# A change to a kernel

A Trainium2 kernel in raw Bass. Each change is traced through the code before it is run; then its result is given, and at the end why.

## The inputs

From the reference program:

~~~python
D_MODEL = 1024
BATCH = 1
SEQ = 256
DEPTH = 1
MOBA_HEADS = 8
MOBA_HEAD_DIM = 64
MOBA_BLOCK = 256
MOBA_TOPK = 3
MOBA_Q_CHUNK = 64
RG_WIDTH = D_MODEL
RG_BLOCKS = 16
RG_BLOCK_DIM = RG_WIDTH // RG_BLOCKS
RG_CONV = 4
RG_C = 8.0
RG_A_MIN = 0.9
RG_A_MAX = 0.999
DIFF_HEADS = 4
DIFF_HEAD_DIM = 64
DIFF_Q_BLOCK = 128
D_FF = 2816
FFN_CONV = 3
N_BRANCHES = 3
RMS_EPS = 1e-6
MOBA_WIDTH = MOBA_HEADS * MOBA_HEAD_DIM
DIFF_QK_WIDTH = DIFF_HEADS * 2 * DIFF_HEAD_DIM
DIFF_V_WIDTH = DIFF_HEADS * 2 * DIFF_HEAD_DIM
IN_WIDTHS = (MOBA_WIDTH, MOBA_WIDTH, MOBA_WIDTH, DIFF_QK_WIDTH, DIFF_QK_WIDTH, DIFF_V_WIDTH, RG_WIDTH, RG_WIDTH, N_BRANCHES * D_MODEL)
IN_COLS = sum(IN_WIDTHS)
_first_inputs = first_inputs
_narrow_inputs = first_inputs
DEPTH_2 = 2
POOL_WINDOWS = (2, 4, 8, 16)
N_POOL_GROUPS = 4
POOL_GROUP_DIM = D_MODEL // 16
POOL_WIDTH = N_POOL_GROUPS * POOL_GROUP_DIM
HEAD_DIM = 64
N_Q_HEADS = D_MODEL // 128
N_KV_HEADS = 2
GROUP = N_Q_HEADS // N_KV_HEADS
def setup_inputs(seed=0):
    out = dict(first_inputs(seed))
    for name, value in second_inputs(seed + 1).items():
        if name != "x":
            out[name + "_2"] = value
    return out
def setup_inputs(seed=0):
    import zlib
    import numpy as np
    out = dict(_drawn_inputs(seed))
    spreads = {}
    factors = {'pool_scale_2': 3.643, 'attn_sinks_2': 8.0}
    for name, (base, spread) in spreads.items():
        noise = np.random.default_rng([zlib.crc32(name.encode()), seed]).standard_normal(out[name].shape)
        drawn = base * np.exp(spread * noise) if base else spread * noise
        out[name] = jnp.asarray(drawn.astype(out[name].dtype))
    for name, factor in factors.items():
        out[name] = (out[name] * factor).astype(out[name].dtype)
    return out
~~~

## The kernel

This version passes the check below. Parts that the changes do not touch are left out, as marked.

~~~python
import math
from contextlib import ExitStack
import numpy as np
import concourse.bass as bass
from concourse import mybir
P = 128
S = 256
DM = 1024
KT = DM // P
HD = 64
FF = 2816
FT = FF // P
UPT = 2 * FT
NQT = S // P
LAYERS2 = 2
MOBA_H, DIFF_H = 8, 4
ALPHA = (2 * LAYERS2) ** 0.25
RMS_EPS, LN_EPS = 1e-6, 1e-5
LAM_INIT = 0.8 - 0.6 * math.exp(-0.3 * 0)
MASKED = -1e30
RING = 3
WIN1, MERGE1 = 64, 16
WIN2, MERGE2 = 38, 8
DOWN_PARTS = (8, 7, 7)
DOWN = KT * len(DOWN_PARTS)
def unit_table():
    units, start = [], {}
    def phase(name, array, tiles, parts):
        start[name] = len(units)
        for t in range(tiles):
            at = 0
            for n in parts:
                units.append((array, t, at, n))
                at += n
    phase("win1", "w_win1", WIN1, (8,))
    phase("merge1", "w_merge1", KT, (8, 8))
    phase("wout1", "w_out1", KT, (8,))
    phase("up1", "w_up1", UPT, (8,))
    phase("down1", "w_down1", KT, DOWN_PARTS)
    for l in range(LAYERS2):
        phase(f"win2{l}", f"w_win2{l}", WIN2, (8,))
        phase(f"merge2{l}", f"w_merge2{l}", KT, (8,))
        phase(f"wout2{l}", f"w_out2{l}", KT, (8,))
        phase(f"up2{l}", f"w_up2{l}", UPT, (8,))
        phase(f"down2{l}", f"w_down2{l}", KT, DOWN_PARTS)
    return units, start
UNITS, START = unit_table()
FFNS = ("1", "20", "21")
COLS = {}
def _columns():
    at = 0
    for name, n in [("norm_mix_g", KT), ("b_gate", 3 * KT), ("rg_conv", 5 * KT), ("rg_b_a", KT), ("rg_b_x", KT),
                    ("rg_lambda", KT), ("subln_g", 1), ("norm_ffn_g", KT), ("ffn_1", 4 * UPT), ("final_g", KT)]:
        COLS[name] = at
        at += n
    for l in range(LAYERS2):
        for name, n in [("pool_scale", 2), ("conv", 6), ("ln1_g", KT), ("ln1_b", KT), ("ffn_2", 3 * UPT),
                        ("ln2_g", KT), ("ln2_b", KT), ("sinks", 8)]:
            COLS[f"{name}{l}"] = at
            at += n
    COLS["lq1"], COLS["lk1"], COLS["lq2"], COLS["lk2"] = (at + HD * i for i in range(4))
    return at + 4 * HD
NCOLS = _columns()
CONST = {"ident": 0, "swap": P, "alibi": 2 * P, "slide": 5 * P, "count": 8 * P, "freq": 8 * P + 2 * S}
NCONST = CONST["freq"] + 1
def constants():
    c = np.zeros((P, NCONST), np.float32)
    c[:, 0:P] = np.eye(P)
    q, k = np.arange(P)[:, None], np.arange(P)[None, :]
    diag = np.where(k <= q, (k - q) * 8.0, MASKED)
    c[:, CONST["alibi"]:CONST["alibi"] + 3 * P] = np.concatenate([diag, (k - q - P) * 8.0, diag], 1)
    own = np.where(k <= q, 0.0, MASKED)
    c[:, CONST["slide"]:CONST["slide"] + 3 * P] = np.concatenate([own, np.where(k > q, 0.0, MASKED), own], 1)
    t = np.arange(S)
    for g, w in enumerate((2, 4, 8, 16)):
        col = CONST["count"] + (g // 2) * S
        c[(g % 2) * 64:(g % 2) * 64 + 64, col:col + S] = 1.0 / np.minimum(t + 1, w)
    half = 8
    for head in (0, 64):
        for i in range(half):
            c[head + half + i, CONST["swap"] + head + i] = -1.0
            c[head + i, CONST["swap"] + head + half + i] = 1.0
            f = np.float32(500000.0) ** (-np.float32(2 * i) / np.float32(16))
            for j in (i, half + i):
                c[head + j, CONST["freq"]] = f
    return c
def schedule():
    slots = {}
    def at(n, *step):
        slots.setdefault(n, []).append(step)
    b = START["win1"]
    for half in range(NQT):
        at(b + 12 + half, "turn_v", 0, half)
    for j in range(MOBA_H):
        at(b + 13 + j, "scores", j)
        at(b + 15 + j, "weights", j)
        at(b + 16 + j, "values", j)
    for half in range(NQT):
        at(b + 25 + half, "turn_v", 1, half)
    for j in range(2 * DIFF_H):
        at(b + 26 + j, "scores", MOBA_H + j)
        if j % 2:
            at(b + 28 + j, "weights", MOBA_H + j // 2)
            at(b + 29 + j, "values", MOBA_H + j // 2)
    for t in range(KT):
        at(b + 40 + t, "rg_gates", t)
    at(b + 38, "diff_stats",)
    at(b + 39, "diff_norm",)
    for t in range(KT):
        at(b + 41 + t, "rg_recip", t)
    at(b + 48, "rg_gelu",)
    at(b + 49, "rg_roots",)
    for t in range(KT):
        at(b + 50 + t, "rg_input", t)
        at(b + 51 + t, "rg_scan", t)
        at(b + 52 + t, "rg_split", t)
    for l in range(LAYERS2):
        b = START[f"win2{l}"]
        at(b + 2, "rope", l, 0)
        at(b + 3, "turn_v2", l)
        for i in range(4):
            at(b + 4 + i, "rope", l, 1 + i)
        for j in range(8):
            g = 16 + 8 * l + j
            at(b + 9 + 2 * j, "scores", g)
            at(b + 11 + 2 * j, "weights", MOBA_H + DIFF_H + 8 * l + j)
            at(b + 12 + 2 * j, "values", MOBA_H + DIFF_H + 8 * l + j)
        at(b + 14, "pool_sums", l)
        at(b + 24, "pool_mix", l)
        for t in range(2):
            at(b + 26 + t, "gated_conv", l, t)
    b = START["win1"]
    for i, name in enumerate(("prepare_scalars", "prepare_turns", "prepare_angles", "prepare_sines", "prepare_series",
                              "prepare_sum", "prepare_softplus", "prepare_cosines")):
        at(b + 1 + i, name)
    order = ("rg_split", "rg_scan", "turn_v", "turn_v2", "rope", "weights", "scores", "values")
    for steps in slots.values():
        steps.sort(key=lambda s: order.index(s[0]) if s[0] in order else len(order))
    return slots
SLOTS = schedule()
def build(nc, args, out):
    f32, r32, i32 = mybir.dt.float32, mybir.dt.float32r, mybir.dt.int32
    ALU, ACT = mybir.AluOpType, mybir.ActivationFunctionType
    ctx = ExitStack()
    with ctx:
        def sb(name, shape, dt=f32, stack=ctx):
            return stack.enter_context(nc.sbuf_tensor(name, shape, dt))
        def sem(name):
            return ctx.enter_context(nc.semaphore(name))
        raw = sb("raw", [P, RING, 8 * P])
        whi = sb("whi", [P, RING, 8 * P], r32)
        wlo = sb("wlo", [P, RING, 8 * P], r32)
        xhi = sb("xhi", [P, KT, S], r32)
        xlo = sb("xlo", [P, KT, S], r32)
        yhi = sb("yhi", [P, 16, S], r32)
        ylo = sb("ylo", [P, 16, S], r32)
        x = sb("x", [P, KT, S])
        rgw = sb("rgw", [P, 2 * KT, P])
        poolw = sb("poolw", [P, 2 * LAYERS2, P])
        const = sb("const", [P, NCONST])
        ones = sb("ones", [P, P])
        ipos = sb("ipos", [P, S], i32)
        soft = sb("soft", [P, 5, KT])
        lamdot = sb("lamdot", [P, HD])
        vec = sb("vec", [P, NCOLS])
        prob = sb("prob", [P, 4, 3 * P])
        probT = sb("probT", [P, 2, 3 * P])
        table = sb("table", [P, 2, 3 * P])
        rope_cs = sb("rope_cs", [P, 2, S])
        tmp = sb("tmp", [P, 4, S])
        acc = sb("acc", [P, 2, S])
        stats = sb("stats", [P, 10])
        small = sb("small", [P, 96])
        with ExitStack() as one:
            u1 = sb("u1", [P, 72, S], stack=one)
        with ExitStack() as two:
            u2 = sb("u2", [P, 44, S], stack=two)
        fhi = sb("fhi", [P, FT, S], r32)
        flo = sb("flo", [P, FT, S], r32)
        dev = sb("dev", [P, KT, S])
        ugate = sb("ugate", [P, 3, S])
        uval = sb("uval", [P, 3, S])
        fprod = sb("fprod", [P, 3, S])
        mean_rows = fprod[:, 2, :]
        diag = fprod[:, 0:2, :]
        pads = sb("pads", [P, 4, 2, 16 + S])
        zpad = sb("zpad", [P, 2, 2 + S])
        QA, KA, VA, QC, KC, VC, XR, RGATE, GATE1 = 0, 4, 8, 12, 16, 20, 24, 32, 40
        va = u1[:, 64:68, :].rearrange("p a s -> p (a s)").rearrange("p (h n) -> p h n", h=2)
        vc = u1[:, 68:72, :].rearrange("p a s -> p (a s)").rearrange("p (h n) -> p h n", h=2)
        K2, V2, Q2, XC, GB, GC, GATE2, VT2 = 0, 1, 2, 8, 10, 12, 14, 38
        NEGM, ROWSUM, RECIP, SINK = 0, 8, 16, 24
        LAMS, NLAM, G08, HBA, HBX, SP2 = 32, 37, 38, 40, 48, 56
        HBG = 64
        DEVIATION, INVERSE, NMEAN, MEAN2, VAR = 0, 2, 4, 6, 8
        def statistic(c, n=2):
            return stats[:, c:c + n]
        def col(name, i=0, n=1):
            a = COLS[name] + i
            return vec[:, a:a + n]
        def cst(name, n):
            return const[:, CONST[name]:CONST[name] + n]
        ident, swap = cst("ident", P), cst("swap", P)
        bank = [ctx.enter_context(nc.psum_tensor(f"bank{i}", [P, 512], f32)) for i in range(8)]
        unit_bank = bank[0:3]
        ps_score, ps_turn, ps_out, ps_stat, ps_misc = bank[3:8]
        square_sums, dev_sums, shift_sum = ps_misc[:, 0:2], ps_score[:, 0:2], ps_stat[:, 0:S]
        spread_inverse, spread_mean = ps_out[:, 0:S], ps_turn[:, 0:S]
        load_vec, load_const, load_rg, load_pos, load_ident = (
            sem(n) for n in ("load_vec", "load_const", "load_rg", "load_pos", "load_ident"))
        load_x = [sem(f"load_x{i}") for i in range(KT // 2)]
        arrived = [sem(f"arrived{i}") for i in range(RING)]
        split_hi, split_lo = sem("split_hi"), sem("split_lo")
        unit_done = sem("unit_done")
        ones_set = sem("ones_set")
        dve_chain, act_chain, pool_chain = sem("dve_chain"), sem("act_chain"), sem("pool_chain")
        scored, logits, expd, weighted, turned, turn_read, valued, out_hi, out_read = (
            sem(n) for n in ("scored", "logits", "expd", "weighted", "turned", "turn_read", "valued", "out_hi", "out_read"))
        tabled = sem("tabled")
        vt_turned, vt_read = sem("vt_turned"), sem("vt_read")
        misc_done, misc_read = sem("misc_done"), sem("misc_read")
        squared, dve_squared, summed, rooted, inverted, spread = (
            sem(n) for n in ("squared", "dve_squared", "summed", "rooted", "inverted", "spread"))
        normed_dve, normed_act, x_hi, x_lo, x_lo_pool = (sem(n) for n in ("normed_dve", "normed_act", "x_hi", "x_lo", "x_lo_pool"))
        res_new = sem("res_new")
        shift_ready, centred, dev_squared, scaled = (sem(n) for n in ("shift_ready", "centred", "dev_squared", "scaled"))
        added_q, added_d = sem("added_q"), sem("added_d")
        dev_summed, mean_ready, mean_spread, mean_copied, var_ready, recentred, recentred_dve, mean_squared = (
            sem(n) for n in ("dev_summed", "mean_ready", "mean_spread", "mean_copied", "var_ready", "recentred", "recentred_dve", "mean_squared"))
        rg_tanh, rg_in, rg_root, rg_hidden, rg_hi, rg_lo, rg_gelu = (
            sem(n) for n in ("rg_tanh", "rg_in", "rg_root", "rg_hidden", "rg_hi", "rg_lo", "rg_gelu"))
        rg_recip, rg_driven, rg_state = sem("rg_recip"), sem("rg_driven"), sem("rg_state")
        conv_start, tap1, conv_done = sem("conv_start"), sem("tap1"), sem("conv_done")
        gelued, product, f_hi, f_lo = sem("gelued"), sem("product"), sem("f_hi"), sem("f_lo")
        branch_read, merged, m_hi, m_lo = sem("branch_read"), sem("merged"), sem("m_hi"), sem("m_lo")
        diff_sq, diff_sum, diff_root, diff_y, diff_hi, diff_lo = (
            sem(n) for n in ("diff_sq", "diff_sum", "diff_root", "diff_y", "diff_hi", "diff_lo"))
        copied = sem("copied")
        angles, sines, roped, lam_exp, prep = sem("angles"), sem("sines"), sem("roped"), sem("lam_exp"), sem("prep")
        pooled, pool_y, pool_hi, pool_lo = sem("pooled"), sem("pool_y"), sem("pool_hi"), sem("pool_lo")
        gconv, gconv_hi, gconv_lo = sem("gconv"), sem("gconv_hi"), sem("gconv_lo")
        stored = sem("stored")
        block = ctx.enter_context(nc.Block())
        def wait(eng, s, base, it=0, per=0):
            if isinstance(it, int):
                if base + it * per > 0:
                    eng.wait_ge(s, base + it * per)
            else:
                eng.wait_ge(s, it * per + base)
        def repeat(eng, name, count, per, body, peel_first=False):
            rounds = count // per
            lo, hi = (1 if peel_first else 0), rounds - 1
            n0 = START[name]
            for i in range(lo * per):
                body(n0 + i, i, 0)
            if hi > lo:
                with eng.Fori(lo, hi) as it:
                    for i in range(per):
                        body(n0 + i, i, it)
            for i in range(hi * per, count):
                body(n0 + i, i, 0)
        def head(j):
            if j < 8:
                return u1, QA + j // 2, KA + j // 2, 64 * (j % 2), 64 * (j % 2), j + 1
            if j < 16:
                h, m = (j - 8) // 2, (j - 8) % 2
                return u1, QC + h, KC + h, 64 * m, 64 * m, 2 * (h + 1)
            i = (j - 16) % 8
            return u2, Q2 + i // 2, K2, 64 * (i % 2), 64 * (i % 2), None
        def score_heads(w):
            if w < 8:
                return [w]
            if w < 12:
                return [8 + 2 * (w - 8), 9 + 2 * (w - 8)]
            return [16 + w - 12]
        def weight_job(j):
            return j if j < 8 else 8 + (j - 8) // 2 if j < 16 else 12 + j - 16
        def outs_before(w):
            return w // 2 if w < 8 else 4 + w - 8 if w < 12 else 8 + (w - 12) // 2
        def tile(ten, t, it=0, per=0):
            return ten[:, t:t + 1, :] if isinstance(it, int) else ten[:, bass.ds(it * per + t, 1), :]
        def tap(cols, width, k, i, it):
            a = COLS[cols] + width * i + k
            return vec[:, a:a + 1] if isinstance(it, int) else vec[:, bass.ds(it * (6 * width) + a, 1)]
        def as_tile(ap):
            return ap.rearrange("p (o s) -> p o s", o=1)
        MISC = {}
        for n in sorted(SLOTS):
            for step in SLOTS[n]:
                if step[0] in ("turn_v", "turn_v2", "rg_gates", "rope", "pool_mix", "diff_stats"):
                    MISC[step] = len(MISC)
        FREE, RESULT, counts = [], {}, {}
        def results(name, n, s):
            RESULT.setdefault(name, len(FREE))
            for _ in range(n):
                counts[s.name] = counts.get(s.name, 0) + 1
                FREE.append((s, counts[s.name]))
        results("win1", 24, copied)
        results("win1", KT, conv_done)
        results("win1", 4 * KT, copied)
        results("merge1", MERGE1, branch_read)
        results("wout1", KT, res_new)
        results("up1", UPT, conv_done)
        results("down1", KT, res_new)
        for l in range(LAYERS2):
            results(f"win2{l}", WIN2, copied)
            results(f"merge2{l}", MERGE2, branch_read)
            results(f"wout2{l}", KT, res_new)
            results(f"up2{l}", UPT, conv_done)
            results(f"down2{l}", KT, res_new)
        def bank_of(r):
            return unit_bank[r % 3]
        def down_bank(name, t):
            return unit_bank[(RESULT[name] + t % 2) % 3]
        def copies_before(l):
            return 7 * KT + WIN2 * l
        BRANCH_BASE = {0: 0, KT: MERGE1, 2 * KT: MERGE1 + MERGE2}
        def branch_bank(r, which, t):
            return unit_bank[r % 3][:, which * S:(which + 1) * S] if which < 2 else (ps_stat, ps_misc)[t % 2][:, S:2 * S]
        def branch_part(base, t, branch):
            if branch == 0:
                return merged_tile(base, t)
            return tmp[:, 2 * (t % 2) + branch - 1, :]
        def merged_tile(base, t):
            return u1[:, XR + t, :] if base == 0 else u2[:, 42 + t % 2, :]
        def gate_tile(l, branch, t):
            return u1[:, GATE1 + branch * KT + t, :] if l is None else u2[:, GATE2 + branch * KT + t, :]
        NORMS = ("mix", "ffn", "final", "ln10", "ln20", "ln11", "ln21")
        XHI = {n: KT * i for i, n in enumerate(NORMS)}
        SUM = {n: i + 1 for i, n in enumerate(NORMS)}
        SQ = {"mix": 0, "ffn": KT // 2, "final": KT // 2 + KT}
        ACCQ = {n: (KT - 2) * i for i, n in enumerate(NORMS)}
        LNI = {"ln10": 0, "ln20": 1, "ln11": 2, "ln21": 3}
        RES = {"ffn": 0, "final": KT, "ln10": 2 * KT, "ln20": 3 * KT, "ln11": 4 * KT, "ln21": 5 * KT}
        POOL_LOW = (4, 6)
        DVE_MOVES = 3
        NORMED, LOW, tally = {}, {}, {}
        def tell(s):
            tally[s.name] = tally.get(s.name, 0) + 1
            return s, tally[s.name]
        def dve_affine(which, t):
            return which not in LNI or (t in (2, 5) if which == NORMS[-1] else t % 2 == 1)
        for n in NORMS:
            for t in range(KT):
                NORMED[n, t] = tell(normed_dve if dve_affine(n, t) else normed_act)
                LOW[n, t] = tell(x_lo_pool if t in POOL_LOW else x_lo)
        def square_place(t, it):
            return as_tile(tmp[:, t % (4 if isinstance(it, int) else 2), :])
        @block.sync
        def _(sp):
            for i in range(KT // 2):
                sp.dma_start(x[:, 2 * i:2 * i + 2, :], args["x"][:, 2 * i:2 * i + 2, :]).then_inc(load_x[i], 16)
            sp.dma_start(ident, args["const"][:, 0:P]).then_inc(load_ident, 16)
            sp.dma_start(vec[:], args["vec"]).then_inc(load_vec, 16)
            def load(n, it=0, per=0):
                array, t, first, blocks = UNITS[n]
                wait(sp, split_lo, n - RING + 1, it, per)
                tiles = per // len(DOWN_PARTS) if array.startswith("w_down") else per
                src = args[array][t:t + 1] if isinstance(it, int) else args[array][bass.ds(it * tiles + t, 1)]
                sp.dma_start(raw[:, n % RING, 0:blocks * P], src[:, :, first * P:(first + blocks) * P].rearrange(
                    "o p n -> (o p) n")).then_inc(arrived[n % RING], 16)
            def loads(name, count, per):
                repeat(sp, name, count, per, lambda n, i, it: load(n, it, per))
            for n in range(RING):
                load(n)
            sp.dma_start(const[:, P:], args["const"][:, P:]).then_inc(load_const, 16)
            sp.dma_start(ipos[:], args["positions"]).then_inc(load_pos, 16)
            sp.dma_start(rgw[:], args["rg_w"]).then_inc(load_rg, 16)
            sp.dma_start(poolw[:], args["pool_w"]).then_inc(load_rg, 16)
            for n in range(RING, WIN1 + MERGE1):
                load(n)
            loads("wout1", KT, 3)
            loads("up1", UPT, 6)
            loads("down1", DOWN, 6)
            for l in range(LAYERS2):
                for n in range(START[f"win2{l}"], START[f"merge2{l}"]):
                    load(n)
                loads(f"merge2{l}", MERGE2, 3)
                loads(f"wout2{l}", KT, 3)
                loads(f"up2{l}", UPT, 6)
                loads(f"down2{l}", DOWN, 6)
            for t in range(KT):
                sp.wait_ge(*NORMED["ln21", t])
                sp.dma_start(out[:, t, :], x[:, t, :]).then_inc(stored, 16)
            sp.wait_ge(stored, 16 * KT)
        @block.gpsimd
        def _(pool):
            count = [0]
            def link(ins):
                count[0] += 1
                ins.then_inc(pool_chain, 1)
                pool.wait_ge(pool_chain, count[0])
            pool.memset(ones[:], 1.0).then_inc(ones_set, 1)
            def step_scores(j):
                slope = head(j)[5]
                if slope is None:
                    return
                if j == 0:
                    pool.wait_ge(load_const, 16)
                wait(pool, logits, j - 1)
                pool.tensor_scalar(table[:, j % 2, :], cst("alibi", 3 * P), 2.0 ** -slope, None, ALU.mult).then_inc(tabled, 1)
# ... lines 402 to 417 left out
            def step_rg_input(t):
                pool.wait_ge(rg_recip, t + 1)
                pool.wait_ge(rg_in, t + 1)
                pool.wait_ge(rg_root, 1)
                xr = u1[:, XR + t, :]
                link(pool.tensor_tensor(xr, xr, u1[:, KC + t, :], ALU.mult))
                link(pool.tensor_tensor(xr, xr, u1[:, VA + t, :], ALU.mult))
                pool.tensor_scalar(u1[:, QA + t, :], u1[:, KC + t, :], 2.0, -1.0, ALU.mult, ALU.add).then_inc(rg_driven, 1)
            def step_rg_scan(t):
                pool.wait_ge(rg_state, t + 1)
                pool.wait_ge(rg_gelu, 1)
                pool.tensor_tensor(u1[:, XR + t, :], u1[:, VA + t, :], u1[:, RGATE + t, :], ALU.mult).then_inc(rg_hidden, 1)
            STEPS = {"scores": step_scores, "pool_sums": step_pool_sums, "rg_input": step_rg_input, "rg_scan": step_rg_scan}
            def steps(n):
                for name, *a in SLOTS.get(n, []):
                    if name in STEPS:
                        STEPS[name](*a)
            def ffn(f, name):
                def low(t, it=0):
                    wait(pool, f_hi, FT * f + t + 1, it, 3)
                    pool.tensor_tensor(tile(flo, t, it, 3), tile(fprod, t % 3), tile(fhi, t, it, 3).bitcast(f32), ALU.subtract) \
                        .then_inc(f_lo, 1)
# ... lines 440 to 462 left out
            def add_tile(t, sums, one, other, done, base):
                if t == 1:
                    pool.tensor_tensor(acc[:, sums, :], other, one, ALU.add).then_inc(done, 1)
                elif t > 1:
                    pool.wait_ge(done, base + t - 1)
                    pool.tensor_tensor(acc[:, sums, :], acc[:, sums, :], one, ALU.add).then_inc(done, 1)
            def low_parts(which, src):
                for t in POOL_LOW:
                    pool.wait_ge(*NORMED[which, t])
                    pool.wait_ge(x_hi, XHI[which] + t + 1)
                    pool.tensor_tensor(xlo[:, t, :], src[:, t, :], xhi[:, t, :].bitcast(f32), ALU.subtract).then_inc(x_lo_pool, 1)
            def add_squares(which):
                for t in range(KT - 1):
                    if which == "mix":
                        pool.wait_ge((squared, dve_squared)[t % 2], t // 2 + 1)
                    else:
                        pool.wait_ge(squared, SQ[which] + t + 1)
                    add_tile(t, 0, dev[:, t, :], dev[:, 0, :], added_q, ACCQ[which])
# ... lines 481 to 514 left out
        def _(act):
            def hi_part(n, it=0, per=0):
                if n >= len(UNITS):
                    return
                blocks = UNITS[n][3]
                wait(act, arrived[n % RING], 16 * (n // RING + 1), it, 16 * per // RING)
                wait(act, unit_done, n - RING + 1, it, per)
                act.activation(whi[:, n % RING, 0:blocks * P], raw[:, n % RING, 0:blocks * P], ACT.Copy).then_inc(split_hi, 1)
            def norm_root(which, eps):
                if which in LNI:
# ... lines 525 to 533 left out
            def load_sqrt():
                act.activation(small[:, 90:91], small[:, 92:93], ACT.Sqrt).then_inc(act_chain, 1)
                sqrt_loads[0] += 1
                act.wait_ge(act_chain, sqrt_loads[0])
            sqrt_loads = [0]
            def eps_col(eps):
                return small[:, 92:93] if eps == RMS_EPS else small[:, 93:94]
# ... lines 541 to 552 left out
            def norm_hi(which, src):
                for t in range(KT):
                    act.wait_ge(*NORMED[which, t])
                    act.activation(xhi[:, t, :], src[:, t, :], ACT.Copy).then_inc(x_hi, 1)
# ... lines 557 to 566 left out
            def step_prepare_sines():
                act.wait_ge(angles, 1)
                act.activation(rope_cs[:, 1, :], tmp[:, 0, :], ACT.Sin).then_inc(sines, 1)
                act.activation(rope_cs[:, 0, :], tmp[:, 0, :], ACT.Sin, scale=0.5).then_inc(sines, 1)
                act.wait_ge(prep, 2)
                act.activation(small[:, SP2:SP2 + KT], small[:, SP2:SP2 + KT], ACT.Exp, scale=-1.0).then_inc(lam_exp, 1)
                act.activation(small[:, LAMS + 2:LAMS + 4], small[:, LAMS:LAMS + 2], ACT.Exp).then_inc(lam_exp, 1)
            def step_turn_v(which, half):
                u = MISC[("turn_v", which, half)]
                act.wait_ge(misc_done, u + 1)
                act.activation((va, vc)[which][:, half, :], ps_misc[:], ACT.Copy).then_inc(misc_read, 1)
            def step_turn_v2(l):
                u = MISC[("turn_v2", l)]
                act.wait_ge(misc_done, u + 1)
                act.activation(u2[:, VT2, :], ps_misc[:, 0:S], ACT.Copy).then_inc(misc_read, 1)
# ... lines 582 to 592 left out
            def step_weights(w):
                act.wait_ge(turned, w + 1)
                wait(act, valued, w - 1)
                act.activation(probT[:, w % 2, :], ps_turn[:, 0:3 * P], ACT.Copy).then_inc(turn_read, 1)
# ... lines 597 to 608 left out
            def step_diff_stats():
                u = MISC[("diff_stats",)]
                act.wait_ge(misc_done, u + 1)
                act.activation(u1[:, VC:VC + 2, :].rearrange("p a s -> p (a s)"), ps_misc[:], ACT.Sqrt, scale=1.0 / P,
                               bias=eps_col(RMS_EPS)).then_inc(misc_read, 1)
                act.wait_ge(diff_sum, 1)
                act.activation(u1[:, VC + 2:VC + 4, :].rearrange("p a s -> p (a s)"), ps_out[:], ACT.Sqrt, scale=1.0 / P,
                               bias=eps_col(RMS_EPS)).then_inc(diff_root, 1)
            def step_diff_norm():
                for h in range(DIFF_H):
                    act.wait_ge(diff_y, h + 1)
                    act.activation(yhi[:, 12 + h, :], u1[:, QC + h, :], ACT.Copy).then_inc(diff_hi, 1)
            def step_rg_gates(t):
                u = MISC[("rg_gates", t)]
                act.wait_ge(misc_done, u + 1)
                wait(act, rg_in, t - 1)
                act.activation(tmp[:, t % 2, :], ps_misc[:, 0:S], ACT.Tanh, scale=0.5, bias=small[:, HBA + t:HBA + t + 1]).then_inc(rg_tanh, 1)
                act.activation(tmp[:, 2 + t % 2, :], ps_misc[:, S:2 * S], ACT.Tanh, scale=0.5, bias=small[:, HBX + t:HBX + t + 1]).then_inc(misc_read, 1)
                act.wait_ge(rg_tanh, 2 * t + 1)
                act.activation(u1[:, QA + t, :], tmp[:, t % 2, :], ACT.Tanh, scale=small[:, SP2 + t:SP2 + t + 1],
                               bias=small[:, SP2 + t:SP2 + t + 1]).then_inc(rg_tanh, 1)
            def step_rg_gelu():
                act.wait_ge(copied, 4 * KT)
                act.activation(u1[:, RGATE:RGATE + KT, :], u1[:, RGATE:RGATE + KT, :], ACT.Gelu_apprx_tanh).then_inc(rg_gelu, 1)
            def step_rg_roots():
                act.wait_ge(rg_tanh, 2 * KT)
                act.wait_ge(diff_lo, DIFF_H)
                act.activation(u1[:, VA:VA + KT, :], u1[:, QA:QA + KT, :], ACT.Sqrt).then_inc(rg_root, 1)
            def step_rg_split(t):
                act.wait_ge(rg_hidden, t + 1)
                act.activation(yhi[:, 4 + t, :], u1[:, XR + t, :], ACT.Copy).then_inc(rg_hi, 1)
            def step_pool_mix(l):
                act.wait_ge(misc_done, MISC[("pool_mix", l)] + 1)
                for t in range(2):
                    act.activation(u2[:, 39 + t, :], ps_misc[:, t * S:(t + 1) * S], ACT.Copy, scale=col(f"pool_scale{l}", t)).then_inc(
                        misc_read if t else pool_y, 1)
                act.wait_ge(pool_y, l + 1)
                act.wait_ge(misc_read, MISC[("pool_mix", l)] + 1)
                act.activation(yhi[:, 0:2, :], u2[:, 39:41, :], ACT.Copy).then_inc(pool_hi, 1)
            def step_gated_conv(l, t):
                act.wait_ge(gconv, 2 * l + t + 1)
                act.activation(yhi[:, 6 + t, :], u2[:, XC + t, :], ACT.Copy).then_inc(gconv_hi, 1)
            STEPS = {"prepare_sines": step_prepare_sines, "turn_v": step_turn_v, "turn_v2": step_turn_v2, "scores": step_scores,
# ... lines 652 to 654 left out
            def steps(n, last):
                early = [s for s in SLOTS.get(n, []) if s[0] == "weights"]
                late = [s for s in SLOTS.get(n, []) if s[0] != "weights"]
                for name, *a in early:
                    STEPS[name](*a)
                if n < last:
                    hi_part(n + 3)
                for name, *a in late:
                    if name in STEPS:
                        STEPS[name](*a)
# ... lines 665 to 677 left out
            def merge(first, per_tile, base):
                for t in range(KT + 1):
                    if t < KT:
                        for u in range(per_tile):
                            hi_part(first + per_tile * t + u + 2)
                    t -= 1
                    if t < 0:
                        continue
                    act.wait_ge(merged, base + t + 1)
                    act.activation(xhi[:, t, :], merged_tile(base, t), ACT.Copy, scale=0.5).then_inc(m_hi, 1)
# ... lines 688 to 711 left out
            def down(name, which):
                def body(n, i, it):
                    hi_part(n + 2, it, 6)
                    if i % 3 == 1 and not (isinstance(it, int) and i < 6):
                        square(which, i // 3 - 2, it)
                load_sqrt()
                repeat(act, name, DOWN, 6, body, peel_first=True)
                square(which, KT - 2)
                square(which, KT - 1)
            def ffn(f, name, cols, silu):
                def high(t, it=0):
                    wait(act, product, FT * f + t + 1, it, 3)
                    act.activation(tile(fhi, t, it, 3), tile(fprod, t % 3), ACT.Copy).then_inc(f_hi, 1)
# ... lines 725 to 774 left out
        def _(pe):
            def product_of(ps, slot, block, hi, lo, first, last):
                w = slice(block * P, (block + 1) * P)
                pe.matmul(ps, whi[:, slot, w], hi, start=first, stop=False)
                pe.matmul(ps, whi[:, slot, w], lo, start=False, stop=False)
                return pe.matmul(ps, wlo[:, slot, w], hi, start=False, stop=last)
            def begin(n, result, it=0, per=0, rper=0):
                wait(pe, split_lo, n + 1, it, per)
                if result is not None and result >= 2:
                    ahead = 0 if isinstance(it, int) else rper
                    done, count = FREE[result - 2 + ahead]
                    wait(pe, done, count - ahead, it, rper)
            def plain(n, result, ps, it=0, per=0, rper=0, ready=None):
                begin(n, result, it, per, rper)
                for k in range(KT):
                    if ready is not None:
                        pe.wait_ge(*ready[k])
                    mm = product_of(ps, n % RING, k, xhi[:, k, :], xlo[:, k, :], k == 0, k == KT - 1)
                mm.then_inc(unit_done, 1)
            def lows(which):
                return [LOW[which, t] for t in range(KT)]
            def token_sums(dst, sources):
                for h in range(2):
                    for i, (src, ready, count) in enumerate(sources):
                        if h == 0:
                            pe.wait_ge(ready, count)
                        mm = pe.matmul(dst[:, h:h + 1], src[:, h * P:(h + 1) * P], ones[:, 0:1], start=(i == 0),
                                       stop=(i == len(sources) - 1))
                return mm
            def spread_out(dst, i):
                return pe.matmul(dst, ones[:], diag[:, i, :], start=True, stop=True)
            def rms(which):
                last = (dve_squared, KT // 2) if which == "mix" else (squared, SQ[which] + KT)
                sources = [(acc[:, 0, :], added_q, ACCQ[which] + KT - 2), (dev[:, KT - 1, :], *last)]
                token_sums(square_sums, sources).then_inc(summed, 1)
                pe.wait_ge(inverted, SUM[which])
                spread_out(spread_inverse, 1).then_inc(spread, 1)
            def layer_norm_shift(which):
                pe.wait_ge(res_new, RES[which] + 1)
                pe.matmul(shift_sum, ones[:], x[:, 0, :], start=True, stop=True).then_inc(shift_ready, 1)
            def layer_norm(which):
                i = LNI[which]
                token_sums(dev_sums, [(acc[:, 1, :], added_d, (KT - 2) * (i + 1)), (dev[:, KT - 1, :], centred, KT * (i + 1))]) \
                    .then_inc(dev_summed, 1)
                token_sums(square_sums, [(acc[:, 0, :], added_q, ACCQ[which] + KT - 2), (tmp[:, 3, :], dev_squared, KT * (i + 1))]) \
                    .then_inc(summed, 1)
                pe.wait_ge(mean_ready, i + 1)
                spread_out(spread_mean, 0).then_inc(mean_spread, 1)
                pe.wait_ge(inverted, SUM[which])
                spread_out(spread_inverse, 1).then_inc(spread, 1)
            def step_turn_v(which, half):
                u = MISC[("turn_v", which, half)]
                pe.wait_ge(copied, 12 * (which + 1))
                wait(pe, misc_read, u)
                for t in range(4):
                    mm = pe.transpose(ps_misc[:, t * P:(t + 1) * P], u1[:, (VA, VC)[which] + t, half * P:(half + 1) * P], ident)
                mm.then_inc(misc_done, 1)
            def step_turn_v2(l):
                u = MISC[("turn_v2", l)]
                pe.wait_ge(copied, copies_before(l) + 2)
                wait(pe, misc_read, u)
                for half in range(NQT):
                    mm = pe.transpose(ps_misc[:, half * P:(half + 1) * P], u2[:, V2, half * P:(half + 1) * P], ident)
                mm.then_inc(misc_done, 1)
            def step_rope(l, i):
                u = MISC[("rope", l, i)]
                tile = K2 if i == 0 else Q2 + i - 1
                pe.wait_ge(copied, copies_before(l) + tile + 1)
                wait(pe, misc_read, u)
                pe.matmul(ps_misc[:, 0:S], swap, u2[:, tile, :], start=True, stop=True).then_inc(misc_done, 1)
# ... lines 845 to 855 left out
            def step_weights(w):
                pe.wait_ge(weighted, w + 1)
                wait(pe, turn_read, w)
                s = score_heads(w)[0] % 4
                for i in range(3):
                    mm = pe.transpose(ps_turn[:, i * P:(i + 1) * P], prob[:, s, i * P:(i + 1) * P], ident)
                mm.then_inc(turned, 1)
# ... lines 863 to 889 left out
            def step_rg_gates(t):
                u = MISC[("rg_gates", t)]
                if t == 0:
                    pe.wait_ge(load_rg, 32)
                pe.wait_ge(conv_done, t + 1)
                wait(pe, misc_read, u)
                for g in range(2):
                    mm = pe.matmul(ps_misc[:, g * S:(g + 1) * S], rgw[:, g * KT + t, :], u1[:, XR + t, :], start=True, stop=True,
                                   skip_group_check=True)
                mm.then_inc(misc_done, 1)
            def step_pool_mix(l):
                u = MISC[("pool_mix", l)]
                pe.wait_ge(pooled, l + 1)
                wait(pe, misc_read, u)
                for t in range(2):
                    mm = pe.matmul(ps_misc[:, t * S:(t + 1) * S], poolw[:, 2 * l + t, :], u2[:, 39 + t, :], start=True, stop=True,
                                   skip_group_check=True)
                mm.then_inc(misc_done, 1)
            STEPS = {"turn_v": step_turn_v, "turn_v2": step_turn_v2, "rope": step_rope, "scores": step_scores,
                     "weights": step_weights, "values": step_values, "diff_stats": step_diff_stats,
                     "rg_gates": step_rg_gates, "pool_mix": step_pool_mix}
            def steps(n):
                for name, *a in SLOTS.get(n, []):
                    if name in STEPS:
                        STEPS[name](*a)
            def merge(first, result, units, ready):
                n, r = first, result
                for t in range(KT):
                    for parts in units:
# ... lines 919 to 923 left out
                        for which, (y, blocks) in enumerate(parts):
                            ps = branch_bank(r, which, t)
                            for k in range(blocks):
                                mm = product_of(ps, n % RING, b, yhi[:, y + k, :], ylo[:, y + k, :], k == 0, k == blocks - 1)
                                b += 1
                        mm.then_inc(unit_done, 1)
                        n, r = n + 1, r + 1
            def wout(name, base, which):
                for t in range(KT):
                    r = RESULT[name] + t
                    plain(START[name] + t, r, bank_of(r)[:, 0:S], ready=[(m_lo, base + k + 1) for k in range(KT)] if t == 0 else None)
                    if t == 1 and which in LNI:
                        layer_norm_shift(which)
            def up(name, which):
                def body(n, i, it):
                    r = RESULT[name] + i
                    plain(n, r, bank_of(r)[:, 0:S], it, 6, 6, ready=lows(which) if i == 0 and isinstance(it, int) else None)
                repeat(pe, name, UPT, 6, body, peel_first=True)
            def down(name, f, which):
                def body(n, i, it):
# ... lines 944 to 948 left out
                    for k in range(DOWN_PARTS[part]):
                        mm = product_of(down_bank(name, t)[:, 0:S], n % RING, k, fhi[:, k0 + k, :], flo[:, k0 + k, :],
                                        k0 + k == 0, k0 + k == FT - 1)
                    mm.then_inc(unit_done, 1)
# ... lines 953 to 983 left out
        def _(dve):
            count = [0]
            def link(ins):
                count[0] += 1
                ins.then_inc(dve_chain, 1)
                dve.wait_ge(dve_chain, count[0])
            def lo_part(n, it=0, per=0):
                if n >= len(UNITS):
                    return
                w = slice(0, UNITS[n][3] * P)
                wait(dve, split_hi, n + 1, it, per)
                dve.tensor_tensor(wlo[:, n % RING, w], raw[:, n % RING, w], whi[:, n % RING, w].bitcast(f32), ALU.subtract) \
                    .then_inc(split_lo, 1)
            def low(dst, src, hi, done):
                dve.tensor_tensor(dst, src, hi.bitcast(f32), ALU.subtract).then_inc(done, 1)
            def on_diagonal(i, c, done):
                for h in range(2):
                    ins = dve.tensor_scalar(diag[:, i, h * P:(h + 1) * P], ident, statistic(c + h, 1), None, ALU.mult)
                ins.then_inc(done, 1)
            def invert(which):
                dve.wait_ge(rooted, SUM[which])
                link(dve.reciprocal(statistic(INVERSE), statistic(DEVIATION)))
                on_diagonal(1, INVERSE, inverted)
                if which in LNI:
                    dve.wait_ge(mean_copied, LNI[which] + 1)
                    for t in range(DVE_MOVES):
                        dve.tensor_tensor(dev[:, t, :], dev[:, t, :], mean_rows, ALU.add).then_inc(recentred_dve, 1)
                dve.wait_ge(spread, SUM[which])
            def low_part(which, t, src):
                if t in POOL_LOW:
                    return
                dve.wait_ge(x_hi, XHI[which] + t + 1)
                dve.wait_ge(*NORMED[which, t])
                low(xlo[:, t, :], src[:, t, :], xhi[:, t, :], x_lo)
            def rms(which, gain, dst):
                invert(which)
                for s in range(KT + 2):
                    if s < KT:
                        dve.scalar_tensor_tensor(dst[:, s, :], x[:, s, :], col(gain, s), spread_inverse, ALU.mult, ALU.mult) \
                            .then_inc(normed_dve, 1)
                    if s >= 2:
                        low_part(which, s - 2, dst)
            def deviation(which, t, it=0):
                wait(dve, shift_ready, LNI[which] + 1)
                wait(dve, res_new, RES[which] + t + 1, it, 2)
                dve.scalar_tensor_tensor(tile(dev, t, it, 2), as_tile(shift_sum), -1.0 / P, tile(x, t, it, 2), ALU.mult, ALU.add) \
                    .then_inc(centred, 1)
# ... lines 1031 to 1066 left out
            def step_prepare_scalars():
                for at, name, n in ((HBA, "rg_b_a", KT), (HBX, "rg_b_x", KT), (HBG, "b_gate", 3 * KT)):
                    dve.tensor_scalar(small[:, at:at + n], col(name, 0, n), 0.5, None, ALU.mult)
                dve.tensor_scalar(small[:, G08:G08 + 1], col("subln_g"), 1.0 - LAM_INIT, None, ALU.mult)
                for i in range(2):
                    link(dve.tensor_tensor_reduce(out=lamdot[:], in0=col(f"lq{i + 1}", 0, HD), in1=col(f"lk{i + 1}", 0, HD), scale=1.0,
                                                  scalar=0.0, op0=ALU.mult, op1=ALU.add, accum_out=small[:, LAMS + i:LAMS + i + 1]))
                link(dve.tensor_scalar(neg, col("rg_lambda", 0, KT), -1.0, None, ALU.mult))
                dve.tensor_tensor(small[:, SP2:SP2 + KT], neg, col("rg_lambda", 0, KT), ALU.max).then_inc(prep, 1)
            def step_prepare_turns():
                dve.wait_ge(load_pos, 16)
                dve.wait_ge(load_const, 16)
                link(dve.tensor_copy(tmp[:, 1, :], ipos[:]))
                link(dve.tensor_scalar(tmp[:, 0, :], tmp[:, 1, :], cst("freq", 1), None, ALU.mult))
                link(dve.tensor_scalar(tmp[:, 1, :], tmp[:, 0, :], 1.0 / (2 * math.pi), None, ALU.mult))
                link(dve.tensor_scalar(tmp[:, 1, :], tmp[:, 1, :], ROUND, None, ALU.add))
                link(dve.tensor_scalar(tmp[:, 1, :], tmp[:, 1, :], -ROUND, None, ALU.add))
            def step_prepare_angles():
                for part in TWO_PI:
                    link(dve.scalar_tensor_tensor(tmp[:, 0, :], tmp[:, 1, :], -part, tmp[:, 0, :], ALU.mult, ALU.add))
                dve.tensor_scalar(tmp[:, 0, :], tmp[:, 0, :], PI32, -PI32, ALU.min, ALU.max).then_inc(angles, 1)
            def step_prepare_series():
                dve.wait_ge(lam_exp, 2)
                y = small[:, SP2:SP2 + KT]
                link(dve.tensor_scalar(z, y, 2.0, None, ALU.add))
                link(dve.reciprocal(z, z))
                link(dve.tensor_tensor(z, z, y, ALU.mult))
                link(dve.tensor_tensor(z2, z, z, ALU.mult))
                link(dve.tensor_scalar(poly, z2, 1.0 / 15, 1.0 / 13, ALU.mult, ALU.add))
                terms(11)
            def terms(*ds):
                for d in ds:
                    link(dve.tensor_tensor(poly, poly, z2, ALU.mult))
                    link(dve.tensor_scalar(poly, poly, 1.0 / d, None, ALU.add))
            def step_prepare_sum():
                terms(9, 7, 5, 3)
            def step_prepare_softplus():
                terms(1)
                link(dve.tensor_tensor(poly, poly, z, ALU.mult))
                link(dve.tensor_scalar(neg, neg, 0.0, 2.0, ALU.max, ALU.mult))
                link(dve.scalar_tensor_tensor(small[:, SP2:SP2 + KT], poly, 4.0, neg, ALU.mult, ALU.add))
                link(dve.tensor_tensor(small[:, NLAM:NLAM + 1], small[:, LAMS + 3:LAMS + 4], small[:, LAMS + 2:LAMS + 3], ALU.subtract))
                link(dve.tensor_scalar(small[:, NLAM:NLAM + 1], small[:, NLAM:NLAM + 1], -LAM_INIT, None, ALU.add))
            def step_prepare_cosines():
                dve.wait_ge(sines, 2)
                link(dve.tensor_tensor(rope_cs[:, 0, :], rope_cs[:, 0, :], rope_cs[:, 0, :], ALU.mult))
                link(dve.tensor_scalar(rope_cs[:, 0, :], rope_cs[:, 0, :], -2.0, 1.0, ALU.mult, ALU.add))
                dve.memset(small[:, 91:92], 0.0).then_inc(prep, 1)
# ... lines 1115 to 1155 left out
            def step_values(w):
                if 8 <= w < 12 or w % 2 == 0:
                    return
                i = w // 2 if w < 8 else 4 + (w - 12) // 2
                y = w // 2 if w < 8 else 2 + ((w - 12) % 8) // 2
                dve.wait_ge(out_hi, i + 1)
                low(ylo[:, y, :], ps_out[:, 0:S], yhi[:, y, :], out_read)
            def step_diff_stats():
                dve.wait_ge(misc_read, MISC[("diff_stats",)] + 1)
                dve.wait_ge(diff_root, 1)
                link(dve.reciprocal(u1[:, VC:VC + 4, :], u1[:, VC:VC + 4, :]))
            def step_diff_norm():
                for h in range(DIFF_H):
                    o = u1[:, QC + h, :]
                    dve.scalar_tensor_tensor(o, o, small[:, G08:G08 + 1], u1[:, VC + h, :], ALU.mult, ALU.mult).then_inc(diff_y, 1)
                for h in range(DIFF_H):
                    dve.wait_ge(diff_hi, h + 1)
                    low(ylo[:, 12 + h, :], u1[:, QC + h, :], yhi[:, 12 + h, :], diff_lo)
            def step_rg_gates(t):
                dve.wait_ge(misc_read, MISC[("rg_gates", t)] + 1)
                xr = u1[:, XR + t, :]
                dve.scalar_tensor_tensor(xr, tmp[:, 2 + t % 2, :], 1.0, xr, ALU.add, ALU.mult).then_inc(rg_in, 1)
            def step_rg_recip(t):
                dve.wait_ge(rg_tanh, 2 * t + 2)
                rec = u1[:, KC + t, :]
                link(dve.tensor_scalar(rec, u1[:, QA + t, :], 1.0, None, ALU.add))
                dve.reciprocal(rec, rec).then_inc(rg_recip, 1)
            def step_rg_scan(t):
                dve.wait_ge(rg_driven, t + 1)
                dve.tensor_tensor_scan(u1[:, VA + t, :], u1[:, QA + t, :], u1[:, XR + t, :], 0.0, ALU.mult, ALU.add).then_inc(rg_state, 1)
            def step_rg_split(t):
                dve.wait_ge(rg_hi, t + 1)
                low(ylo[:, 4 + t, :], u1[:, XR + t, :], yhi[:, 4 + t, :], rg_lo)
            def step_rope(l, i):
                dve.wait_ge(misc_done, MISC[("rope", l, i)] + 1)
                t = u2[:, K2 if i == 0 else Q2 + i - 1, :]
                wait(dve, roped, 5 * l + i)
                dve.tensor_tensor(tmp[:, 3, :], ps_misc[:, 0:S], rope_cs[:, 1, :], ALU.mult).then_inc(misc_read, 1)
                link(dve.tensor_tensor(t, t, rope_cs[:, 0, :], ALU.mult))
                dve.wait_ge(misc_read, MISC[("rope", l, i)] + 1)
                dve.tensor_tensor(t, t, tmp[:, 3, :], ALU.add).then_inc(roped, 1)
            def step_pool_mix(l):
                dve.wait_ge(pool_hi, l + 1)
                dve.tensor_tensor(ylo[:, 0:2, :], u2[:, 39:41, :], yhi[:, 0:2, :].bitcast(f32), ALU.subtract).then_inc(pool_lo, 1)
# ... lines 1200 to 1211 left out
            STEPS = {"prepare_scalars": step_prepare_scalars, "prepare_turns": step_prepare_turns,
# ... lines 1213 to 1217 left out
            def steps(n, last):
                for name, *a in SLOTS.get(n + 1, []):
                    if name == "weights":
                        STEPS[name](*a)
                if n < last:
                    lo_part(n + 3)
                for name, *a in SLOTS.get(n, []):
                    if name in STEPS and name != "weights":
                        STEPS[name](*a)
            def merge(l, first, result, units, base):
                def split(t):
                    dve.wait_ge(m_hi, base + t + 1)
                    dve.scalar_tensor_tensor(xlo[:, t, :], merged_tile(base, t), 0.5, xhi[:, t, :].bitcast(f32), ALU.mult,
                                             ALU.subtract).then_inc(m_lo, 1)
# ... lines 1232 to 1247 left out
            def residual(name, t, n, alpha, bank, it=0, per=0, tiles=0):
                wait(dve, unit_done, n + 1, it, per)
                dve.scalar_tensor_tensor(tile(x, t, it, tiles), tile(x, t, it, tiles), alpha, as_tile(bank[:, 0:S]), ALU.mult, ALU.add) \
                    .then_inc(res_new, 1)
            def wout(name, which, alpha):
                for t in range(KT):
                    lo_part(START[name] + t + 2)
                    if which in LNI and t >= 2:
                        for u in [0, 1] if t == 2 else [t - 1]:
                            deviation(which, u)
                    residual(name, t, START[name] + t, alpha, bank_of(RESULT[name] + t))
                if which in LNI:
                    deviation(which, KT - 1)
# ... lines 1261 to 1274 left out
                def body(n, i, it):
                    lo_part(n + 2, it, 6)
                    t = i // 3
                    if which in LNI and i % 3 == 0 and not (isinstance(it, int) and t < 2):
                        deviation(which, t - 2, it)
                    if i % 3 == 2:
                        if which in LNI and t == KT - 1:
                            deviation(which, KT - 2)
                        residual(name, t, n, alpha, down_bank(name, t), it, 6, 2)
# ... lines 1284 to 1313 left out
ROUND = 1.5 * 2.0 ** 23
def _two_pi_parts():
    parts, rest = [], 2 * math.pi
    for _ in range(4):
        e = math.floor(math.log2(rest)) - 9
        p = math.floor(rest / 2.0 ** e) * 2.0 ** e
        parts.append(p)
        rest -= p
    return parts
TWO_PI = _two_pi_parts()
PI32 = 3.1415925
def _tiles(w):
    k, n = w.shape
    return np.ascontiguousarray(w.reshape(k // P, P, n // P, P).transpose(2, 1, 0, 3).reshape(n // P, P, k))
def _cols(v):
    return v.reshape(-1, P).T
def _block_diagonal(w):
    t = w.shape[0] // 2
    out = np.zeros((P, t, P), w.dtype)
    for i in range(2 * t):
        h = 64 * (i % 2)
        out[h:h + 64, i // 2, h:h + 64] = w[i]
    return out
def _interleave(a):
    s = a.shape[:-1]
    return a.reshape(*s, 2, FT, P).swapaxes(-3, -2).reshape(*s, 2 * FF)
def _heads_in_pairs(a):
    s = a.shape[:-1]
    return a.reshape(*s, 2, 4, HD).swapaxes(-3, -2).reshape(*s, 8 * HD)
# ... lines 1343 to 1351 left out
    def put(name, cols):
        vec[:, COLS[name]:COLS[name] + cols.shape[1]] = cols
    def by_tile(rows):
        return np.stack([_cols(r) for r in rows], 2).reshape(P, -1)
# ... lines 1356 to 1387 left out
def kernel(**inputs):
    import concourse.bacc as bacc
    from concourse.bass_utils import run_bass_kernel_spmd
    arrays = layout({k: np.asarray(v) for k, v in inputs.items()})
    nc = bacc.Bacc("TRN2", target_bir_lowering=False, num_devices=1)
    args = {n: nc.dram_tensor(f"in_{n}", a.shape, mybir.dt.from_np(a.dtype), kind="ExternalInput").ap() for n, a in arrays.items()}
    out = nc.dram_tensor("out_x", (P, KT, S), mybir.dt.float32, kind="ExternalOutput").ap()
    build(nc, args, out)
    r = run_bass_kernel_spmd(nc, [{f"in_{n}": a for n, a in arrays.items()}], core_ids=[0])
    return np.ascontiguousarray(r.results[0]["out_x"].transpose(2, 1, 0).reshape(1, S, DM))
~~~

## The check

Each version is built for the chip and then run in the instruction-level simulator with its race detector on. The run must end, and the outputs must be finite and agree with the reference within bounds. A version can fail by a data race, a semaphore race, a deadlock, NaN or inf, wrong values, a read of memory that it has not written, or a refusal by the build. The simulator fills memory that was never written with NaN and refuses most reads of bytes that still belong to an earlier tile.

## Change 1, to the kernel above

~~~diff
--- before.py
+++ after.py
@@ -147,9 +147,6 @@
             return stack.enter_context(nc.sbuf_tensor(name, shape, dt))
         def sem(name):
             return ctx.enter_context(nc.semaphore(name))
-        raw = sb("raw", [P, RING, 8 * P])
-        whi = sb("whi", [P, RING, 8 * P], r32)
-        wlo = sb("wlo", [P, RING, 8 * P], r32)
         xhi = sb("xhi", [P, KT, S], r32)
         xlo = sb("xlo", [P, KT, S], r32)
         yhi = sb("yhi", [P, 16, S], r32)
@@ -185,6 +182,10 @@
         diag = fprod[:, 0:2, :]
         pads = sb("pads", [P, 4, 2, 16 + S])
         zpad = sb("zpad", [P, 2, 2 + S])
+        sb("line_w", [P, 136])
+        raw = sb("raw", [P, RING, 8 * P])
+        whi = sb("whi", [P, RING, 8 * P], r32)
+        wlo = sb("wlo", [P, RING, 8 * P], r32)
         QA, KA, VA, QC, KC, VC, XR, RGATE, GATE1 = 0, 4, 8, 12, 16, 20, 24, 32, 40
         va = u1[:, 64:68, :].rearrange("p a s -> p (a s)").rearrange("p (h n) -> p h n", h=2)
         vc = u1[:, 68:72, :].rearrange("p a s -> p (a s)").rearrange("p (h n) -> p h n", h=2)
~~~

### Trace

1. The diff, in order.
   - Hunk 1 removes `raw`, `whi` and `wlo`, each `[P, RING, 8 * P]`, from the head of the SBUF list. Everything declared after them can move down.
   - Hunk 2 adds `sb("line_w", [P, 136])` after `zpad`, then declares the same three tensors with the same shapes and dtypes. No instruction, semaphore, PSUM bank or index changes.

2. Scope of the moved tensors. `u1` is entered on the stack `one` and `u2` on `two`. Both stacks close at once, so the bytes are given back while the handles stay in use. `fhi`, declared next on `ctx`, therefore starts where `u1` and `u2` start. The kernel deliberately overlays phase 1 data with the FFN buffers. `raw`, `whi` and `wlo` carry weights in every phase, from `for n in range(RING): load(n)` onward, while `u1` is live. Question: do the three ring tensors now lie over `u1`?

3. Bytes per partition from the shared start.
   - `u1`: 72 * 256 * 4 = 73728.
   - `u2`: 44 * 1024 = 45056.
   - `fhi` and `flo`: 22 * 1024 = 22528 each, reaching 45056.
   - `dev`: 8192, reaching 53248.
   - `ugate`, `uval`, `fprod`: 3072 each, reaching 62464.
   - `pads`: 4 * 2 * 272 * 4 = 8704, reaching 71168.
   - `zpad`: 2 * 258 * 4 = 2064, reaching 73232.

   At 73232 a ring tensor would cover the last 496 bytes of `u1`, inside tile 71, which `vc = u1[:, 68:72, :]` uses. The added `line_w` takes 136 * 4 = 544 bytes, reaching at least 73776. `raw` thus starts at least 48 bytes past the end of `u1`. Padding of a size or start by the allocator could only push `raw` further up. The overlap is closed by the `line_w` line.

4. Does `line_w` itself need a writer? It covers about offsets 73232 to 73776, partly over `u1` tile 71. Its handle is discarded, so no instruction reads or writes it under that name, and no other printed tensor has that name. It can create neither an unwritten read nor a race.

5. Other overlays. `fhi` through `zpad` keep their order and sizes, as do `u1` and `u2`, so each keeps its offset from the shared start. `pads` still covers 62464 to 71168 and `zpad` 71168 to 73232 against `u1` tiles 61 to 71. Those conflicts are governed by the same waits over the same relative bytes. The tensors from `xhi` to `small` were disjoint permanent allocations and stay so. The highest index used on `u1` is 71 (`68:72`) and on `u2` is 43 (`42 + t % 2`), so no printed access runs past its tensor into the ring.

6. Ring traffic at the new place.
   - Unit 0: SP writes `raw[:, 0]`, and `arrived[0]` reaches 16. ACT waits for 16 and writes `whi[:, 0]`. VectorE waits `split_hi >= 1` and writes `wlo[:, 0]`. PE waits `split_lo >= 1`.
   - Unit 3: SP waits `split_lo >= 1` before refilling slot 0. ACT waits `arrived[0] >= 32` and `unit_done >= 1`.
   - Unit 40 uses slot 1: `split_lo >= 38`, `arrived[1] >= 16 * 14`, `unit_done >= 38`.
   - The last unit follows the same formula, and `if n >= len(UNITS): return` guards the splits that run ahead.

   Each slot is still written before it is read, and the ring shares no byte with a tensor that lacks these waits.

7. Space, since the kernel is nearly full. Permanent tensors before the shared start:
   - `xhi`, `xlo`, `x`, `rgw`: 32768. `yhi` and `ylo`: 32768. `poolw`: 2048. Sum 67584.
   - `const`: 1537 * 4 = 6148. `ones` 512, `ipos` 1024, `soft` 160, `lamdot` 256. Sum 75684.
   - `vec`: 289 + 360 + 256 = 905 columns, 3620 bytes. Sum 79304.
   - `prob` 6144, `probT` 3072, `table` 3072, `rope_cs` 2048, `tmp` 4096, `acc` 2048, `stats` 40, `small` 384. Sum 100208.

   The ring is 3 * 3 * 4096 = 36864. The old peak was 100208 + 36864 + 73728 = 210800. The new peak is 100208 + 73776 + 36864 = 210848. The Trainium skill's SBUF page gives about 208 KiB usable, leaving about 2,000 bytes. Rounding the few odd sizes (6148, 3620, 40, 2064) to 32 bytes adds 28 + 28 + 24 + 16 = 96. It fits.

8. Operand legality. All new starts are multiples of 4, which meets the element alignment that the SBUF page requires for 4-byte types. Every tensor still spans 128 partitions from partition 0, so no VectorE operand changes quadrant. Shapes and dtypes are as before.

9. Several bodies are left out (for example `step_values`, `norm_affine`), but they address tensors by handle, and no handle changed shape. The riskiest new access is the DMA into `raw[:, 0]` while `u1` tile 71 is live. The 544-byte `line_w` separates them by at least 48 bytes. No fault was found, and the forecast is that the version passes.

Verdict before the run: it passes the check (chance of passing: 95 in 100).

### Result

The version passed the check. It also gave the right result on a Trainium2 chip.

## Why change 1 passed

A near version failed with a data race:

~~~text
RaceCondition: Single-core race (core 0)
WRITE(u1) without proper synchronization with prior op WRITE(raw) that updates arrived0 to 176, but this WRITE only waited on arrived0 >= 160. The prior op is SDMA packets on HWDGE queue of SP (qSPDynamicHW) engines 0,1,2,3,4,5,6,7,8,9,10,11,12,13,14,15 (#40 on engine 0).
Prior Instruction I-120 :  SP DMACopy wait:S[split_lo]>=28 out=[dt.float32@raw_set:[[3072, 128], [1, 1024]]] in=[dt.float32@in_w_win1_set+3932160:[[1024, 128], [1, 1024]]] queue=qSPDynamicHW mode=Copy oob_is_err=True cce_op=AluOpType.bypass single_packet=False ant_dge_precooked=True  update:S[arrived0]+=16
[cut]
~~~

From that version to this one:

~~~diff
--- before.py
+++ after.py
@@ -183,6 +183,6 @@
         pads = sb("pads", [P, 4, 2, 16 + S])
         zpad = sb("zpad", [P, 2, 2 + S])
+        sb("line_w", [P, 136])
         raw = sb("raw", [P, RING, 8 * P])
-        sb("line_w", [P, 4])
         whi = sb("whi", [P, RING, 8 * P], r32)
         wlo = sb("wlo", [P, RING, 8 * P], r32)
~~~

The two inner `ExitStack` blocks close at once, so `fhi` and the tensors after it reuse the bytes of `u1`. From that shared start `u1` spans 73728 bytes, while `fhi` through `zpad` end at 73232. `sb("line_w", [P, 136])` adds 544 bytes, so `raw` begins at 73776 or above, which is at least 48 bytes past `u1`.

In the near version `raw` follows `zpad` directly. Its slot 0 covers up to the last 496 bytes of `u1`, inside tile 71, and the `[P, 4]` spacer after `raw` protects nothing. The message's DMA has `split_lo` >= 28 and brings `arrived0` to 176. That is the eleventh load of slot 0, unit 30, written at offset 0 of each `raw` row.

The racing write had waited only for 160, the count of unit 27. The likely writer is `step_turn_v(1, 1)` on ScalarE, into `vc[:, 1, :]` (tiles 70 and 71). It runs at unit 26, after `hi_part(29)`. `hi_part(30)`, which waits for 176, comes one unit later. The waits order only the ring's own reuse, so disjoint addresses must keep `u1` out of it. The code gives this rule, and the message confirms the overlap.

The trace in hindsight. The forecast was right. Step 3 decided it: up to 496 bytes of possible overlap, and a start at 73776 or above against an end at 73728. The byte sums of steps 3 and 7 recount exactly before padding, as do the semaphore values of step 6. The near version's run confirms the danger that step 2 put as a question and step 3 worked out. The result settles the space doubt of step 7, where about 210,900 of about 212,800 bytes are used, and the padding doubt, since no rounding brought `raw` back over `u1`. Step 9 rested on left-out bodies such as `step_values` and `norm_affine`; the passing run covers them.

To carry over. When tensors used all through a kernel are moved behind buffers that reuse a closed stack's bytes, add up both sides from the shared start. Check that the first moved tensor begins past the longest overlaid one, and that any spacer stands before it.
